# A change to a kernel

A Trainium2 kernel in raw Bass. Each change is traced through the code before it is run; then its result is given, and at the end why.

## The inputs

From the reference program:

~~~python
D_MODEL = 1024
BATCH = 1
SEQ = 512
DEPTH = 1
CTX_LEN = 256
GRID_W = 64
EPS = 1e-6
N_ATTN_HEADS = 8
ATTN_DH = 64
ATTN_DV = 2 * ATTN_DH
ATTN_QK_DIM = N_ATTN_HEADS * 2 * ATTN_DH
ATTN_V_DIM = N_ATTN_HEADS * ATTN_DV
ATTN_SCALE = ATTN_DH ** -0.5
ATTN_QBLOCK = 128
ROPE_THETA = 10000.0
ROPE_AXIS_DIM = ATTN_DH // 2
D_SSD = D_MODEL
SSD_HEADDIM = 64
SSD_HEADS = D_SSD // SSD_HEADDIM
SSD_GROUPS = 4
SSD_HPG = SSD_HEADS // SSD_GROUPS
SSD_STATE = 128
SSD_CONV_W = 3
SSD_CHUNK = 64
XBC_DIM = D_SSD + 2 * SSD_GROUPS * SSD_STATE
IN_SPLITS = (ATTN_QK_DIM, 2 * ATTN_QK_DIM, 2 * ATTN_QK_DIM + ATTN_V_DIM, 2 * ATTN_QK_DIM + ATTN_V_DIM + D_SSD, 2 * ATTN_QK_DIM + ATTN_V_DIM + D_SSD + XBC_DIM, 2 * ATTN_QK_DIM + ATTN_V_DIM + D_SSD + XBC_DIM + 2 * SSD_HEADS)
IN_COLS = IN_SPLITS[-1] + 2 * D_MODEL
N_EXPERTS = 64
EXPERT_FF = 256
SHARED_FF = 256
TOP_K = 8
N_EXPERT_GROUPS = 8
TOPK_GROUPS = 4
ROUTED_SCALE = 2.5
MOE_BLOCK = 128
DEPTH_2 = 2
HEAD_DIM = 64
def setup_inputs(seed=0):
    out = dict(first_inputs(seed))
    for name, value in second_inputs(seed + 1).items():
        if name != "x":
            out[name + "_2"] = value
    return out
def setup_inputs(seed=0):
    import zlib
    import numpy as np
    out = dict(_drawn_inputs(seed))
    spreads = {}
    factors = {'lam_k2': 2.92, 'd_skip': 2.817, 'conv_b_2': 4.95}
    for name, (base, spread) in spreads.items():
        noise = np.random.default_rng([zlib.crc32(name.encode()), seed]).standard_normal(out[name].shape)
        drawn = base * np.exp(spread * noise) if base else spread * noise
        out[name] = jnp.asarray(drawn.astype(out[name].dtype))
    for name, factor in factors.items():
        out[name] = (out[name] * factor).astype(out[name].dtype)
    return out
~~~

## The kernel

This version passes the check below. Parts that the changes do not touch are left out, as marked.

~~~python
import itertools
import numpy as np
import concourse.bass as bass
from concourse import mybir
from contextlib import ExitStack
F32 = mybir.dt.float32
ACT = mybir.ActivationFunctionType
ALU = mybir.AluOpType
AX = mybir.AxisListType.X
P = 128
D = 1024
KD = D // P
SEQ = 512
NT = SEQ // P
CTX = 256
# ... lines 16 to 20 left out
RAW_SLOTS, PART = 4, 2048
class Link:
    def __init__(self, sem):
        self.sem, self.n = sem, 0
# ... lines 25 to 35 left out
class Chip:
# ... lines 37 to 41 left out
        self.ps = ctx.enter_context(nc.psum_tensor("banks", [P, 8, GW], F32))
        self.x = self.sb(ctx, "x_tok", [P, NT, D])
        self.hT = self.sb(ctx, "hT", [P, KD, SEQ])
        self.ident = self.sb(ctx, "ident", [P, P])
# ... lines 46 to 67 left out
    def over(self, tensor, name, shape, dt, skip=0):
# ... lines 69 to 73 left out
    def sem(self, name):
        self.uid += 1
        s = self.nc.alloc_semaphore(f"{name}_{self.uid}")
        self.sems.append(s)
        return s
# ... lines 79 to 86 left out
    for parts in tiles:
# ... lines 88 to 90 left out
        for at, k, w, src in parts:
# ... lines 92 to 111 left out
class SplitRing:
# ... lines 113 to 121 left out
        self.kept, self.settled = None, False
# ... lines 123 to 128 left out
        self.parts = [bufs[0:2], bufs[2:4]]
# ... lines 130 to 132 left out
    def load(self, sp, tiles):
        tiles, self.early = tiles[self.early:], 0
        for parts in tiles:
# ... lines 136 to 141 left out
            at = 0
# ... lines 143 to 325 left out
def project_residual(c, w, K, lhs, gain_b, pair=None, f=None, spare=(), x_back=None):
# ... lines 327 to 329 left out
    with ExitStack() as s:
# ... lines 331 to 341 left out
        copied = c.sem("pr_copied")
# ... lines 343 to 352 left out
        def _(pe):
            for i, hf in tiles:
# ... lines 355 to 359 left out
                for t in range(NT):
                    tok = slice(t * P, (t + 1) * P)
                    for j in range(n):
                        at = 4 * (i % 2) + j
# ... lines 364 to 421 left out
B_HEADS = 16
# ... lines 423 to 426 left out
def attention(c, units):
    nc = c.nc
    U = len(units)
    with ExitStack() as s:
# ... lines 431 to 433 left out
        scored = c.sem("at_scored")
# ... lines 435 to 438 left out
        copied = c.sem("at_copied")
# ... lines 440 to 508 left out
def project_heads(c, jobs, src, ahead=None, given=None, spare=(), scratch=None, pool_work=None, beside=None, tables=None, late=None, first=None):
# ... lines 510 to 514 left out
    with ExitStack() as s:
        parts = given or (c.sb(s, "src_high", [P, KD, SEQ], F32R), c.sb(s, "src_low", [P, KD, SEQ], F32R))
# ... lines 517 to 630 left out
class Rows:
# ... lines 632 to 638 left out
    def root(self, c, pool, t):
        at = slice(t, t + 1)
# ... lines 641 to 644 left out
class Turn:
    def __init__(self, c, row, xg, rs, rooted, banks, high, low):
        self.row, self.xg, self.rs, self.rooted, self.banks, self.high, self.low = row, xg, rs, rooted, banks, high, low
# ... lines 648 to 665 left out
    def high_out(self, c, act, t):
        for h in range(2):
            act.wait_ge(self.turned, 2 * t + h + 1)
            c.nc.scalar.activation(self.high(t, h), self.half(c, t, h), ACT.Copy).then_inc(self.highs, 1)
# ... lines 670 to 673 left out
class Residual:
# ... lines 675 to 691 left out
    def root(self, c, pool, t):
        at = slice(t, t + 1)
        pool.wait_ge(self.squared, t + 1)
        c.nc.gpsimd.tensor_scalar(self.mean[:, at], self.mean[:, at], EPS, None, ALU.add).then_inc(self.lifted, 1)
        pool.wait_ge(self.lifted, t + 1)
        c.nc.gpsimd.tensor_tensor(self.rs[:, at], self.mean[:, at], c.half[:, 0:1], ALU.pow).then_inc(self.rooted, 1)
# ... lines 698 to 820 left out
def ffn(c, l, big, src, gain, next_rows, ahead, early, store):
    nc, t = c.nc, c.t
    w_up, w_down = t["w_up_2"][l], t["w_down_2"][l]
    with ExitStack() as s:
# ... lines 825 to 898 left out
        def _(act):
            def lhs_part(i):
# ... lines 901 to 906 left out
                nc.scalar.activation(parts_of(i)[0], gT[:, first:first + n], ACT.Copy).then_inc(lhs_high, 1)
# ... lines 908 to 1003 left out
class ForgetBeside:
# ... lines 1005 to 1009 left out
    def sp(self, sp):
        t, fx = self.t, self.fx
        sp.dma_start(fx.tri[:, 0], t["tri"][0]).then_inc(self.landed, 16)
        sp.dma_start(fx.tri[:, 1], t["tri"][4]).then_inc(self.landed, 16)
        sp.dma_start(fx.tri[:, 2], t["causal"]).then_inc(self.landed, 16)
        sp.dma_start(self.bf[:], t["b_f_2"].unsqueeze(0).to_broadcast([P, B_HEADS])).then_inc(self.landed, 16)
        sp.dma_start(fx.pick[:], t["pick"]).then_inc(self.landed, 16)
# ... lines 1017 to 1025 left out
    def act(self, act, i):
# ... lines 1027 to 1032 left out
        if i == 9:
            act.wait_ge(self.summed, 1)
            c.nc.scalar.activation(fx.chigh[:], c.ps[0:3 * B_HEADS, 4], ACT.Copy).then_inc(self.parted, 1)
# ... lines 1036 to 1056 left out
class FoxRoom:
# ... lines 1058 to 1065 left out
        self.pick, self.pick_r = c.over(c.gate, "minus_head_plain", [P, B_HEADS, P], F32), c.over(c.gate, "minus_head", [P, B_HEADS, P], F32R)
# ... lines 1067 to 1072 left out
        self.tri = c.over(rows, "triangles", [P, 3, P], F32, D + SEQ)
        self.prepared, self.cleared = c.sem("fox_prepared"), c.sem("fox_cleared")
    def more(self, c):
        at = c.split.highs % 2
        small, lent = c.split.kept[2 - 2 * at:4 - 2 * at]
# ... lines 1078 to 1104 left out
def fox(c, t, room):
# ... lines 1106 to 1111 left out
    with ExitStack() as s:
        nm = c.sb(s, "minus_max", [P, 4])
        l = c.sb(s, "sums", [P, PB])
        scored = c.sem("fox_scored")
# ... lines 1116 to 1119 left out
        copied = c.sem("fox_copied")
# ... lines 1121 to 1130 left out
        def _(pool):
# ... lines 1132 to 1134 left out
            for f in range(2, KD):
                pool.wait_ge(scored, 8 * (f - 1))
                room.prepare(c, pool, f)
        @block.tensor
        def _(pe):
            for n in range(U + 5):
                if n < U:
# ... lines 1142 to 1154 left out
                    nc.tensor.matmul(c.ps[:, n % 4, i * P:W], room.ident_r[:], room.causal_r[:], start=False, stop=True).then_inc(scored, 1)
                if 0 <= n - 3 < U:
                    j = n - 3
                    pe.wait_ge(normed, j + 1)
                    if j >= 2:
                        pe.wait_ge(copied, j - 1)
# ... lines 1161 to 1164 left out
                if j >= 0 and j % NT == NT - 1:
                    h = j // NT
                    f, half = divmod(h, 2)
                    pe.wait_ge(copied, j + 1)
# ... lines 1169 to 1175 left out
        def _(act):
            for n in range(U + 6):
# ... lines 1178 to 1184 left out
                if 0 <= n - 3 < U:
# ... lines 1186 to 1190 left out
                    nc.scalar.activation(pT[:, NT * (h % 2):NT * (h % 2) + i + 1, i * P:(i + 1) * P],
                                         c.ps[:, 4 + j % 2, 0:(i + 1) * P].rearrange("p (b n) -> p b n", n=P), ACT.Copy).then_inc(copied, 1)
                j = n - 6
                if j >= 0 and j % 8 == 7:
                    f = j // 8
                    act.wait_ge(headed, 2 * f + 2)
                    nc.scalar.activation(oT[0][:, f], c.ps[:, 6 + f % 2], ACT.Copy).then_inc(highed, 1)
# ... lines 1198 to 1200 left out
        def _(dve):
            for n in range(U + 7):
                if n < U:
                    dve.wait_ge(scored, n + 1)
                    if n >= 4:
                        dve.wait_ge(expd, n - 3)
                    nc.vector.tensor_reduce(nm[:, n % 4:n % 4 + 1], scores(n), AX, ALU.max, negate=True).then_inc(maxed, 1)
# ... lines 1208 to 1222 left out
def dilated_out(c, s, o, m, l, pair, tiles):
# ... lines 1224 to 1242 left out
    def _(act):
# ... lines 1244 to 1247 left out
        for cc in range(4):
            for h in range(2):
                act.wait_ge(turned, 2 * cc + h + 1)
                nc.scalar.activation(dst(0, cc, h), bank(cc, h), ACT.Copy).then_inc(highs, 1)
    @block.vector
    def _(dve):
        g = lambda i: lse[:, :, 4 * i:4 * i + 4]
        L = lambda ins: c.vlink(dve, ins)
# ... lines 1256 to 1259 left out
        nc.vector.tensor_tensor(lse[:].rearrange("p t (g h) -> p t g h", g=3), lse[:].rearrange("p t (g h) -> p t g h", g=3),
                                top[:].unsqueeze(2).to_broadcast([P, NT, 3, 4]), ALU.subtract).then_inc(ready, 1)
# ... lines 1262 to 1269 left out
        for cc in range(4):
            oc = o[:, cc].rearrange("p (h d) -> p h d", d=DH)
            nc.vector.tensor_tensor(oc, oc, lse[:, cc].unsqueeze(2).to_broadcast([P, A_HEADS, DH]), ALU.mult).then_inc(mixed, 1)
# ... lines 1273 to 1287 left out
def block2(c, out, y_dram, acc):
    nc, t = c.nc, c.t
    gains = t["norm_gains_2"]
    def row(sp, dst, src, landed):
        sp.dma_start(dst, src.to_broadcast([P, D])).then_inc(landed, 16)
# ... lines 1293 to 1296 left out
    with ExitStack() as s2:
        kept = [c.over(acc, f"weight_part{i}", [P, PART], F32R, i * PART) for i in range(2)]
        kept += [c.sb(s2, f"weight_part{i}", [P, PART], F32R) for i in range(2, 4)]
        c.split.kept = kept if c.split.highs % 2 else kept[2:4] + kept[0:2]
# ... lines 1301 to 1322 left out
        with ExitStack() as s:
# ... lines 1324 to 1326 left out
            with ExitStack() as sa:
# ... lines 1328 to 1333 left out
                mask = c.sb(sa, "diagonal_masks", [P, 2, P])
# ... lines 1335 to 1338 left out
                def masks(sp):
                    sp.dma_start(band[:], t["band"].rearrange("a p n -> p a n")).then_inc(landed, 16)
                    sp.dma_start(mask[:], t["diag"].rearrange("a p n -> p a n")).then_inc(landed, 16)
# ... lines 1342 to 1433 left out
        c.split.kept = None
def constants():
# ... lines 1436 to 1445 left out
    pick = np.zeros((P, B_HEADS, P))
# ... lines 1447 to 1480 left out
SSD_H, SSD_G, SSD_P = 16, 4, 64
TC = NC + NT
# ... lines 1483 to 1505 left out
COND, ADA_B, PRE_MIX, PRE_FFN, SSD_GAIN, TAPS, CONV_B, SUBLN = 0, 16, 64, 72, 80, 88, 136, 152
COLUMNS = 153
def front(c, h, hc, low, lowc, lam, cond, subln, ssd_gain, yT, xt, btok, bT, cT, taps, bias, loads, conv_first):
    nc, t = c.nc, c.t
    flat = lambda a: a[:].rearrange("p a b -> p (a b)")
    with ExitStack() as s:
# ... lines 1512 to 1550 left out
        def _(sp):
# ... lines 1552 to 1557 left out
            sp.dma_start(c.ident[:], t["ident"]).then_inc(ident_in, 16)
# ... lines 1559 to 1564 left out
            sp.dma_start(lv, t["lambdas"].unsqueeze(0).to_broadcast([P, 4, 64])).then_inc(lambda_in, 16)
# ... lines 1566 to 1612 left out
        def _(act):
# ... lines 1614 to 1617 left out
            def take(i):
                act.wait_ge(turned, 2 * i + 2)
                nc.scalar.activation(place(i, 1), bank(i, 1), ACT.Copy).then_inc(taken_a, 1)
# ... lines 1621 to 1656 left out
        def _(dve):
# ... lines 1658 to 1671 left out
            def column(i):
                kind, half = 1 - i % 2, i // 2
                m = mcol[half][:, i % 2]
                at = ADA_B + 8 * kind + 4 * half
# ... lines 1676 to 1684 left out
            def parts(k):
# ... lines 1686 to 1731 left out
            nc.vector.reduce_sum(le[:, 0:1], lp[:, 0], AX).then_inc(lamd, 1)
            nc.vector.reduce_sum(le[:, 1:2], lp[:, 1], AX).then_inc(lamd, 1)
# ... lines 1734 to 1744 left out
def ssd(c, s0, w_in, h, hc, xt, yT, first):
# ... lines 1746 to 1752 left out
    tri = c.sb(s0, "triangles", [P, 5, P])
    LE, GT, GE, LT, ONES = range(5)
# ... lines 1755 to 1758 left out
    with ExitStack() as s:
        btok = c.sb(s, "B_tokens", [P, TC, SSD_G * P])
        with ExitStack() as b:
# ... lines 1762 to 1767 left out
            def loads(sp, landed):
                sp.dma_start(arow[:], t["a_log"].rearrange("a d h -> a (d h)").to_broadcast([P, 2 * SSD_H])).then_inc(landed, 16)
                sp.dma_start(dbias[:], t["dt_bias"].rearrange("a d h -> a (d h)").to_broadcast([P, 2 * SSD_H])).then_inc(landed, 16)
                sp.dma_start(tri[:], t["tri"].rearrange("a p n -> p a n")).then_inc(landed, 16)
                sp.dma_start(drow[:], t["d_skip"].to_broadcast([P, SSD_H])).then_inc(landed, 16)
# ... lines 1773 to 1775 left out
            with ExitStack() as bb:
# ... lines 1777 to 1789 left out
                def _(pe):
# ... lines 1791 to 1800 left out
                    for tile in range(TC):
                        bank, at = 1 + tile // 3, (tile % 3) * 6 * SSD_H
# ... lines 1803 to 1807 left out
                def _(act):
                    c.split.high(c, act)
                    nc.scalar.activation(arow[:], arow[:], ACT.Exp).then_inc(step, 1)
                    for n, (bank, a, z) in enumerate(((3, 0, CTX), (4, CTX, CTX + SEQ))):
                        act.wait_ge(across, n + 1)
                        nc.scalar.activation(raw[:, a:z], c.ps[0:2 * SSD_H, bank, 0:z - a], ACT.Copy).then_inc(rawed, 1)
# ... lines 1814 to 1821 left out
                def _(dve):
# ... lines 1823 to 1831 left out
                    nc.vector.tensor_tensor(da[:], dt[:], arow[:].unsqueeze(1).to_broadcast([P, TC, 32]), ALU.mult).then_inc(step, 1)
        c.split.kept = None
        with ExitStack() as b:
            wt = c.sb(b, "end_weights", [P, TC, 2 * SSD_H])
# ... lines 1836 to 1838 left out
            kept = c.sem("st_kept")
# ... lines 1840 to 1855 left out
            def _(pe):
                for i, (d, ch, _, _) in enumerate(plan):
                    pe.wait_ge(weighted, i + 1)
                    if i >= 2:
                        pe.wait_ge(kept, i - 1)
# ... lines 1861 to 1865 left out
            def _(dve):
# ... lines 1867 to 1869 left out
                def weigh(i):
# ... lines 1871 to 1873 left out
                    nc.vector.tensor_tensor(xw[:, i % 2].rearrange("p (h q) -> p h q", q=SSD_P), xt[:, ch].rearrange("p (h q) -> p h q", q=SSD_P),
                                            wt[:, ch, 16 * d:16 * d + 16].unsqueeze(2).to_broadcast([P, SSD_H, SSD_P]), ALU.mult).then_inc(weighted, 1)
                weigh(0)
                for i, (d, ch, to, frm) in enumerate(plan):
                    if i + 1 < len(plan):
                        weigh(i + 1)
                    if i >= 2:
                        dve.wait_ge(kept, i - 1)
                    new = hs[d][:, to]
                    psum = c.ps[:, 2 * (i % 2):2 * (i % 2) + 2].rearrange("p b n -> p (b n)")
                    if frm is None:
                        dve.wait_ge(outer, i + 1)
                        nc.vector.tensor_copy(new, psum).then_inc(kept, 1)
                    else:
# ... lines 1888 to 1890 left out
                        nc.vector.tensor_tensor(new, new, psum, ALU.add).then_inc(kept, 1)
                c.split.low_ahead(c, dve)
    with ExitStack() as s:
# ... lines 1894 to 1925 left out
        def _(pool):
            def root(j):
                at = slice(j, j + 1)
                pool.wait_ge(squared, j + 1)
                nc.gpsimd.tensor_scalar(rs[:, at], rs[:, at], EPS, None, ALU.add).then_inc(lifted, 1)
                pool.wait_ge(lifted, j + 1)
                nc.gpsimd.tensor_tensor(rs[:, at], rs[:, at], c.half[:, 0:1], ALU.pow).then_inc(rooted, 1)
# ... lines 1933 to 1948 left out
        def _(pe):
            for i in range(U + 1):
# ... lines 1951 to 1965 left out
                if i:
# ... lines 1967 to 1969 left out
                    for hd in range(HG):
                        at = slice(hd * SSD_P, (hd + 1) * SSD_P)
# ... lines 1972 to 2046 left out
    c.split.kept = None
# ... lines 2048 to 2054 left out
def conv_project(c, w_in, h, hc, xt, bT, cT, btok, taps, bias, scratch):
    nc = c.nc
    N = 16
    ALL = CTX + SEQ
    parts = lambda i: ((0, CTX), (CTX, ALL)) if i < 12 else ((CTX, ALL),)
    with ExitStack() as s:
# ... lines 2061 to 2103 left out
        def _(act):
            c.split.high(c, act)
            for i in range(N + 2):
# ... lines 2107 to 2120 left out
                if i and i - 1 < 12:
                    j = i - 1
                    act.wait_ge(turned, j + 1)
                    nc.scalar.activation(tokens(j, 4, 6), c.ps[:, 5 + 2 * (j % 2), 0:2 * P].rearrange("p (t n) -> p t n", n=P), ACT.Copy).then_inc(taken_a, 1)
# ... lines 2125 to 2145 left out
def diff_attention(c, w_in, h, hc, lam, oT, gcol):
    nc, t = c.nc, c.t
    ALL = CTX + SEQ
    with ExitStack() as s:
        o = c.sb(s, "heads_out", [P, NT, D])
        ss = c.sb(s, "sum_squares", [P, NT, 8])
        with ExitStack() as sa:
# ... lines 2153 to 2158 left out
            for hh in range(2):
                with ExitStack() as sh:
# ... lines 2161 to 2163 left out
                    parts = list(zip(h, hc))
# ... lines 2165 to 2200 left out
        with ExitStack() as b:
# ... lines 2202 to 2204 left out
            def _(pool):
                pool.wait_ge(step, 1)
                nc.gpsimd.tensor_tensor(ss[:], ss[:], c.half[:].unsqueeze(1).to_broadcast([P, NT, 8]), ALU.pow).then_inc(step, 1)
# ... lines 2208 to 2216 left out
def diff_units(c, hh, qT, qp, kh, kl, v, o, ss, lam, scratch):
    nc = c.nc
    ALL = CTX + SEQ
# ... lines 2220 to 2222 left out
    with ExitStack() as s:
# ... lines 2224 to 2231 left out
        scored = c.sem("du_scored")
# ... lines 2233 to 2236 left out
        copied = c.sem("du_copied")
# ... lines 2238 to 2243 left out
        def _(pool):
            for i, (tile, h) in enumerate(units):
                if i >= 2:
                    pool.wait_ge(scored, i - 1)
# ... lines 2248 to 2256 left out
        def _(pe):
# ... lines 2258 to 2266 left out
            for i in range(U + 3):
# ... lines 2268 to 2280 left out
                if j >= 0:
                    h = units[j][1]
                    pe.wait_ge(copied, j + 1)
# ... lines 2284 to 2286 left out
                if i < U:
                    score(i, 1, ((0, 256), (256, ALL))).then_inc(scored, 1)
        @block.scalar
        def _(act):
            for i in range(1, U + 3):
                j, e = i - 3, i - 1
                if j >= 0:
# ... lines 2294 to 2296 left out
                    nc.scalar.activation(prT[:, j % 2].rearrange("p t n -> p (t n)"), c.ps[:, 6:8].rearrange("p b n -> p (b n)")[:, 0:ALL], ACT.Copy).then_inc(copied, 1)
# ... lines 2298 to 2313 left out
        def _(dve):
            L = lambda ins: c.vlink(dve, ins)
            for i in range(1, U + 2):
                e, k = i - 1, i - 2
                if e < U:
                    dve.wait_ge(scored, e + 1)
                    if e >= 2:
                        dve.wait_ge(expd, 2 * (e - 1))
                    nc.vector.tensor_reduce(mx[:, e % 2], scores(e).rearrange("p (m n) -> p m n", n=ALL), AX, ALU.max, negate=True).then_inc(maxed, 1)
# ... lines 2323 to 2334 left out
def merge(c, w_in, h, yT, oT, spare, cond):
    nc, t = c.nc, c.t
    with ExitStack() as s:
        mT = c.sb(s, "mergedT", [P, KD, SEQ])
        x_back = c.sem("x_back")
        with ExitStack() as b:
# ... lines 2341 to 2343 left out
            sg = c.sb(b, "sigmoids", [P, 2, SEQ])
# ... lines 2345 to 2362 left out
            def _(pool):
                for j in range(STEPS):
                    if j == 2:
                        for i, kind in enumerate((2, 5)):
                            nc.gpsimd.dma_start(c.gate[:, i], t["b_ada"][:, kind * D:(kind + 1) * D].to_broadcast([P, D])).then_inc(bias_in, 16)
# ... lines 2368 to 2371 left out
                for i, name in enumerate(("g_post_mix", "g_post_ffn")):
                    nc.gpsimd.dma_start(stage[i], t[name].to_broadcast([P, D])).then_inc(post_in, 16)
# ... lines 2374 to 2404 left out
            def _(act):
                c.split.high(c, act)
                for i in range(KD):
# ... lines 2408 to 2412 left out
                    nc.scalar.activation(sg[:].rearrange("p v n -> p (v n)"), c.ps[:, 4 * (i % 2):4 * (i % 2) + 2].rearrange("p b n -> p (b n)"),
                                         ACT.Sigmoid).then_inc(sigd, 1)
            @block.vector
            def _(dve):
# ... lines 2417 to 2448 left out
                for i in range(KD):
# ... lines 2450 to 2467 left out
                    nc.vector.tensor_tensor(tmp[:], c.ps[:, b0 + 3], sg[:, 1], ALU.mult)
                    L(nc.vector.tensor_tensor(mT[:, i], c.ps[:, b0 + 2], sg[:, 0], ALU.mult))
# ... lines 2470 to 2473 left out
EXPERTS, TOP_K, GROUPS, TOP_GROUPS, EF = 64, 8, 8, 4, 256
ROUTED_SCALE = 2.5
MOST_LATER = SEQ * TOP_K // P
MOST_BLOCKS = MOST_LATER + EXPERTS
TABLE = MOST_BLOCKS + 8
SKIPPED = 1 << 20
PICKED = -3e30
def moe(c, acc):
# ... lines 2482 to 2484 left out
    y_dram = nc.dram_tensor("expert_rows", (SEQ * TOP_K, D), F32, kind="Internal").ap()
    with ExitStack() as s:
        experts(c, s, h_dram, table, y_dram, acc)
    return y_dram
def experts(c, s, h_dram, table, y_dram, acc):
    nc, t = c.nc, c.t
    gate_w, up_w, down_w = (t[n][0] for n in ("w_e_gate", "w_e_up", "w_e_down"))
    by_slot = table.rearrange("(p b) w -> p b w", p=P)
# ... lines 2493 to 2498 stand in the diff
    lent_r = c.rounded(lent)
    used = [0]
    def carve(shape, dt=F32, parts=P, at=None):
        n = int(np.prod(shape))
        if at is None:
            at = used[0]
            used[0] += n
            assert used[0] <= 5632
        flat = lent[0:parts, at:at + n]
        if dt != F32:
            flat = flat.bitcast(dt)
        if len(shape) == 1:
            return flat
        names = "abc"[:len(shape)]
        return flat.rearrange(f"p ({' '.join(names)}) -> p {' '.join(names)}", **{k: v for k, v in zip(names, shape)})
    y = [lent[:, p * D:(p + 1) * D] for p in range(2)]
    x_low = [lent_r[:, (2 + p) * D:(3 + p) * D].rearrange("p (k n) -> p k n", n=P) for p in range(2)]
    sl, hid = ([lent[:, (at + p) * EF:(at + p + 1) * EF] for p in range(2)] for at in (16, 18))
    hid_low = [lent_r[:, (20 + p) * EF:(21 + p) * EF].rearrange("p (k n) -> p k n", n=P) for p in range(2)]
    tri = carve([3, P])
    bias, small, iota = carve([E]), carve([64 + 8]), carve([TABLE])
    init = carve([TABLE, 4], I32)
    pay = carve([NT, TOP_K, 4], I32)
    sg, sel, mask, key, wt, dest = (carve([NT, E]) for _ in range(6))
    top = carve([NT * GROUPS, 8])
    gs = carve([NT, GROUPS])
    tot, cnt, nbw, over, start = carve([NT]), carve([4], parts=E), carve([P], parts=E), carve([TABLE], parts=E), carve([E])
    got = carve([2, NT, TOP_K])
# ... lines 2527 to 2533 stand in the diff
    pair, equal = squared(pair), squared(equal)
    erow = c.sb(s, "block_expert", [1, TABLE], I32)
    count = c.sb(s, "block_count", [1, 1], I32)
    gu_more = c.sb(s, "gate_up", [P, KD * GW])
    d_more = c.sb(s, "down", [P, 2 * D])
    halved = lambda flat: [flat[:, i * flat.shape[1] // 2:(i + 1) * flat.shape[1] // 2] for i in range(2)]
    flat3 = lambda a: a[:].rearrange("p a n -> p (a n)")
# ... lines 2541 to 2545 left out
    wd = [as_d(a) for a in [d_more[:]] + halved(flat3(c.hT))]
    wd_low = [as_d(a) for a in [c.rounded(d_more)[:]] + halved(flat3(c.rounded(c.hT)))]
    router = ring[0][:, 0:KD * E].rearrange("p (k n) -> p k n", n=E)
    sh_down_w = as_d(ring[0][:, KD * E:KD * E + 2 * D])
# ... lines 2550 to 2552 left out
    sh_up_in, sh_down_in = c.sem("sh_up_in"), c.sem("sh_down_in")
    def load_gate_up(sp, n):
        i = n % SETS
        for v, (w, sem) in enumerate(((gate_w, gate_in), (up_w, up_in))):
# ... lines 2557 to 2559 left out
    def ahead(sp):
        sp.dma_start(router, cols(t["w_router"][0], 0, E)).then_inc(landed, 16)
        for i, m in enumerate((0, 3, 4)):
            sp.dma_start(tri[:, i], t["tri"][m]).then_inc(landed, 16)
        sp.dma_start(bias, t["router_bias"].to_broadcast([P, E])).then_inc(landed, 16)
        sp.dma_start(pay, t["payload"]).then_inc(landed, 16)
        sp.dma_start(small, t["rank"].to_broadcast([P, 72])).then_inc(landed, 16)
        sp.dma_start(iota, t["blocks"].to_broadcast([P, TABLE])).then_inc(landed, 16)
        sp.dma_start(init, t["table"].rearrange("(p n) w -> p n w", p=P)).then_inc(landed, 16)
        for v, name in enumerate(("w_sh_gate", "w_sh_up")):
            sp.dma_start(sh_up_w[:, v], cols(t[name][0], 0, EF)).then_inc(sh_up_in, 16)
# ... lines 2571 to 2575 left out
    norm_transpose(c, c.x, NT, [(lambda k, tile: c.hT[:, k, tile * P:(tile + 1) * P],
# ... lines 2577 to 2579 left out
    sh_silu, sh_hid = sh[:, 0:2], sh[:, 2:4]
    gu_high = [as_gu(flat3(a)) for a in (c.sb(s, "gate_up_high", [P, 2 * KD, EF], F32R), c.rounded(ht))]
    wd_high = [as_d(flat3(a)) for a in (c.sb(s, "down_high", [P, 2, D], F32R), c.rounded(sh))]
    tab = c.sb(s, "block_rows", [P, N, 4], I32)
    fetch = two("fetch_rows", [P, 4], I32)
    give = two("give_rows", [P, 4], I32)
    xg = two("gathered", [P, D])
    x_all = two("gatheredT", [P, KD, P])
# ... lines 2588 to 2594 stand in the diff
    tabled, cleared = c.sem("rows_in"), c.sem("gathered_cleared")
    gathered, scattered = sems("gathered"), sems("scattered")
    gu_rounded, gu_parted, d_rounded, d_parted = c.sem("gate_up_rounded"), c.sem("gate_up_parted"), c.sem("down_rounded"), c.sem("down_parted")
    x_turned, x_rounded, x_parted = c.sem("x_turned"), c.sem("x_rounded"), c.sem("x_parted")
    up_done, silud, gated = c.sem("up_done"), c.sem("silued"), c.sem("gated")
    hid_turned, hid_rounded, hid_parted = c.sem("hid_turned"), c.sem("hid_rounded"), c.sem("hid_parted")
    down_done, y_ready = c.sem("down_done"), c.sem("y_ready")
# ... lines 2602 to 2606 left out
    with ExitStack() as sb:
# ... lines 2608 to 2612 left out
        def _(sp):
# ... lines 2614 to 2628 left out
            for tile in range(NT):
                sp.wait_ge(copied, 2 * tile + 2)
# ... lines 2631 to 2666 left out
        def _(pool):
# ... lines 2668 to 2672 left out
            def scatter(n):
                pool.wait_ge(y_ready, n + 1)
                nc.gpsimd.indirect_dma_start(y_dram, bass.IndirectOffsetOnAxis(tab[:, n, 2:3], 0), y[n % 2][:], None,
                                             bounds_check=SEQ * TOP_K - 1, oob_is_err=False).then_inc(scattered[n % 2], 16)
# ... lines 2677 to 2682 left out
            for tile in range(NT):
                pool.wait_ge(filled, tile + 1)
                for r in range(TOP_K):
                    nc.gpsimd.indirect_dma_start(table, bass.IndirectOffsetOnAxis(desti[:, tile, r:r + 1], 0), pay[:, tile, r], None).then_inc(sent, 16)
            pool.wait_ge(sent, 16 * NT * TOP_K)
# ... lines 2688 to 2714 left out
            with pool.Fori(0, n, 2) as i:
# ... lines 2716 to 2723 left out
                for p in range(2):
# ... lines 2725 to 2727 left out
                    nc.gpsimd.indirect_dma_start(y_dram, bass.IndirectOffsetOnAxis(give[p][:, 2:3], 0), y[p][:], None,
                                                 bounds_check=SEQ * TOP_K - 1, oob_is_err=False).then_inc(l_scattered[p], 16)
# ... lines 2730 to 2740 left out
        def _(pe):
# ... lines 2742 to 2745 left out
            def turn_x(p):
                for k in range(KD):
                    last = nc.tensor.transpose(c.ps[:, 5 + k // 4, (k % 4) * P:(k % 4 + 1) * P], xg[p][:, k * P:(k + 1) * P], c.ident[:])
                return last
            def turn_hid(p):
                for k in range(2):
                    last = nc.tensor.transpose(c.ps[:, 2, k * P:(k + 1) * P], hid[p][:, k * P:(k + 1) * P], c.ident[:])
# ... lines 2753 to 2789 stand in the diff
            shared_up(1, 1, range(KD)).then_inc(sh_up, 1)
            pe.wait_ge(sh_down_in, 16)
            pe.wait_ge(sh_gated, 2)
            for tile in range(NT):
                if tile == 2:
                    pe.wait_ge(listed, 1)
                if tile == 3:
                    pe.wait_ge(evicted, 1)
                for hf in range(2):
                    for k in range(2):
                        last = mm1(c.ps[:, (2, 4, 6, 2)[tile] + hf], sh_hid[:, k, tile * P:(tile + 1) * P], sh_down_w[:, k, hf * GW:(hf + 1) * GW], start=k == 0, stop=k == 1)
# ... lines 2801 to 2851 left out
            with pe.Fori(0, n, 2) as i:
                for p in range(2):
# ... lines 2854 to 2857 left out
                    for k in range(KD):
                        last = nc.tensor.matmul(c.ps[:, p], x_all[p][:, k], gu[lset[p]][:, :, k], start=k == 0, stop=k == KD - 1)
# ... lines 2860 to 2876 left out
        def _(act):
            x_bank = c.ps[:, 5:7].rearrange("p b (k n) -> p (b k) n", n=P)
            y_bank = c.ps[:, 3:5].rearrange("p b n -> p (b n)")
            def round_gate_up(n):
# ... lines 2881 to 2883 left out
                for v, landed in enumerate((gate_in, up_in)):
                    act.wait_ge(landed[i], 16 * (n // SETS + 1))
                    nc.scalar.activation(gu_high[n % 2][:, v], gu[i][:, v], ACT.Copy).then_inc(gu_rounded, 1)
            def round_down(n):
# ... lines 2888 to 2890 left out
                nc.scalar.activation(wd_high[n % 2][:], wd[n % SETS], ACT.Copy).then_inc(d_rounded, 1)
            def round_x(n):
                act.wait_ge(x_turned, n + 1)
                if n >= 2:
                    act.wait_ge(up_done, n - 1)
                nc.scalar.activation(x_high[n % 2][:], x_bank, ACT.Copy).then_inc(x_rounded, 1)
            def round_hid(n):
                act.wait_ge(hid_turned, n + 1)
                if n >= 2:
                    act.wait_ge(down_done, n - 1)
# ... lines 2901 to 2911 stand in the diff
                nc.scalar.activation(sh_silu[:, f], c.ps[:, 2 + 2 * f], ACT.Silu).then_inc(sh_silud, 1)
            for tile in range(NT):
                act.wait_ge(sh_down, tile + 1)
                b = (2, 4, 6, 2)[tile]
                nc.scalar.activation(acc[:, tile], c.ps[:, b:b + 2].rearrange("p b n -> p (b n)"), ACT.Copy).then_inc(evicted, 1)
            act.wait_ge(stored, 16 * NT)
            act.wait_ge(tabled, 16)
            for n in range(2):
                round_x(n)
            for n in range(N + 1):
# ... lines 2922 to 2933 left out
                if n:
# ... lines 2935 to 2938 left out
                    nc.scalar.activation(y[m % 2][:], y_bank, ACT.Copy, scale=tab[:, m, 1:2].bitcast(F32)).then_inc(y_ready, 1)
            def x_left_half(p):
                nc.scalar.activation(x_all[p][:, 0:4], c.ps[:, 5].rearrange("p (k n) -> p k n", n=P), ACT.Copy).then_inc(l_x_left[p], 2)
# ... lines 2942 to 2951 left out
            with act.Fori(0, n, 2) as i:
# ... lines 2953 to 2956 left out
                for p in range(2):
# ... lines 2958 to 2962 left out
                    nc.scalar.activation(y[p][:], y_bank, ACT.Copy, scale=give[p][:, 1:2].bitcast(F32)).then_inc(l_y_ready[p], 2)
        @block.vector
        def _(dve):
# ... lines 2966 to 2979 left out
            dve.wait_ge(scored, 1)
            L(V.tensor_tensor(sel, sg, bias.unsqueeze(1).to_broadcast([P, NT, E]), ALU.add))
# ... lines 2982 to 2985 left out
            for tile in range(NT):
                other = gs[:, tile].unsqueeze(1).to_broadcast([P, GROUPS, GROUPS])
                own = gs[:, tile].unsqueeze(2).to_broadcast([P, GROUPS, GROUPS])
                V.tensor_tensor(pair[:, tile], other, own, ALU.is_gt)
                ins = V.tensor_tensor(equal[:, tile], other, own, ALU.is_equal)
            L(ins)
            earlier = small[:, 0:64].rearrange("p (i j) -> p i j", j=GROUPS)
# ... lines 2993 to 2996 left out
            L(V.tensor_reduce(gs, pair, AX, ALU.add))
            L(V.tensor_scalar(gs, gs, float(TOP_GROUPS), None, ALU.is_lt))
            for tile in range(NT):
                ins = V.tensor_tensor(per_group(sel[:, tile]), per_group(sel[:, tile]), gs[:, tile].unsqueeze(2).to_broadcast([P, GROUPS, 8]), ALU.mult)
            L(ins)
            L(V.tensor_scalar(gs, gs, -1.0, -NEG, ALU.add, ALU.mult))
            for tile in range(NT):
                ins = V.tensor_tensor(per_group(sel[:, tile]), per_group(sel[:, tile]), gs[:, tile].unsqueeze(2).to_broadcast([P, GROUPS, 8]), ALU.add)
            L(ins)
            for tile in range(NT):
                ins = V.max(top[:, tile], sel[:, tile])
            L(ins)
            for tile in range(NT):
                ins = V.match_replace(mask[:, tile], top[:, tile], sel[:, tile], PICKED)
# ... lines 3011 to 3032 stand in the diff
            L(V.scalar_tensor_tensor(nth, rank, float(2 * P), late, ALU.is_ge, ALU.add))
            L(V.scalar_tensor_tensor(nth, rank, float(3 * P), nth, ALU.is_ge, ALU.add))
# ... lines 3035 to 3057 stand in the diff
            dve.wait_ge(numbered, 1)
            L(V.tensor_scalar(nrow, c.ps[0:1, 7, 0:TABLE], float(E - 1), None, ALU.min))
            L(V.tensor_copy(erow[:], nrow))
            L(V.tensor_reduce(nrow[:, 0:1], c.ps[0:1, 0, 5 * E:6 * E], AX, ALU.max))
            L(V.tensor_scalar(even[:, 0:TABLE // 2], iota[0:1, 0:TABLE:2], nrow[:, 0:1], None, ALU.is_lt))
            L(V.tensor_reduce(nrow[:, 1:2], even[:, 0:TABLE // 2], AX, ALU.add))
            L(V.tensor_scalar(nrow[:, 2:3], nrow[:, 1:2], 1.0, 2.0, ALU.max, ALU.mult))
# ... lines 3065 to 3085 left out
            def x_right_half(p):
                nc.vector.tensor_copy(x_all[p][:, 4:8], c.ps[:, 6].rearrange("p (k n) -> p k n", n=P)).then_inc(l_x_right[p], 2)
# ... lines 3088 to 3107 left out
def combine_norm(c, y_dram, acc, turn, rows, load_row, ahead, room):
    nc = c.nc
    HALF = TOP_K // 2
    with ExitStack() as s:
        got = c.sb(s, "expert_rows", [P, 4, HALF, D])
# ... lines 3113 to 3121 left out
        src = y_dram.rearrange("(t p r) d -> t p r d", p=P, r=TOP_K)
# ... lines 3123 to 3125 left out
        def _(sp):
            for t in range(NT):
                for half in range(2):
# ... lines 3129 to 3133 left out
                    sp.dma_start(got[:, u % 4], src[t][:, half * HALF:(half + 1) * HALF]).then_inc(landed[u % 4], 16)
# ... lines 3135 to 3138 left out
        def _(pe):
            def add(t):
# ... lines 3141 to 3143 left out
                r = got[:, (2 * t) % 4]
                for hf in range(2):
                    cut = slice(hf * GW, (hf + 1) * GW)
                    out = c.ps[:, 2 * (t % 2) + hf]
                    nc.tensor.matmul(out, c.ident[:], acc[:, t, cut], start=True, stop=False)
                    for n in range(HALF):
                        last = nc.tensor.matmul(out, c.ident[:], r[:, n, cut], start=False, stop=n == HALF - 1)
# ... lines 3151 to 3190 left out
        def _(pool):
            def root(t):
                at = slice(t, t + 1)
                pool.wait_ge(squared, t + 1)
                nc.gpsimd.tensor_scalar(mean[:, at], mean[:, at], EPS, None, ALU.add).then_inc(lifted, 1)
                pool.wait_ge(lifted, t + 1)
                nc.gpsimd.tensor_tensor(rs[:, at], mean[:, at], c.half[:, 0:1], ALU.pow).then_inc(rooted, 1)
# ... lines 3198 to 3201 left out
        def _(dve):
# ... lines 3203 to 3208 left out
            def total(t):
                dve.wait_ge(summed, t + 1)
                dve.wait_ge(halved, t + 1)
                nc.vector.tensor_tensor(acc[:, t], got[:, (2 * t + 1) % 4, 0], sums(t), ALU.add).then_inc(totalled, 1)
# ... lines 3213 to 3262 left out
def laid_out(inputs):
    f = {k: np.asarray(v, dtype=np.float32) for k, v in inputs.items()}
    by_column = lambda a: a.reshape(-1, P).T
    parts = [np.stack([f["c"][0].reshape(KD, P).T, f["c_ctx"].reshape(KD, P).T], -1).reshape(P, 2 * KD), by_column(f["b_ada"][0]),
# ... lines 3267 to 3288 left out
~~~

## The check

Each version is built for the chip and then run in the instruction-level simulator with its race detector on. The run must end, and the outputs must be finite and agree with the reference within bounds. A version can fail by a data race, a semaphore race, a deadlock, NaN or inf, wrong values, a read of memory that it has not written, or a refusal by the build. The simulator fills memory that was never written with NaN and refuses most reads of bytes that still belong to an earlier tile.

## Change 1, to the kernel above

~~~diff
--- before.py
+++ after.py
@@ -2493,6 +2493,7 @@
     N = E = EXPERTS
     SETS = 3
     LE, LT, ONES = range(3)
+    TURNED_AT = (6, 4, 2, 6)
     two = lambda name, shape, dt=F32: [c.sb(s, f"{name}{p}", shape, dt) for p in range(2)]
     sems = lambda name, n=2: [c.sem(f"{name}{p}") for p in range(n)]
     lent = c.sb(s, "lent", [P, 5632])
@@ -2527,7 +2528,8 @@
     desti = carve([NT, TOP_K], I32)
     nrow, even = carve([TABLE], parts=1), carve([TABLE], parts=1)
     at = used[0]
-    pick = carve([3, TOP_K, E])
+    pick = carve([2, TOP_K, E])
+    by_expert = carve([SEQ], parts=E)
     pair, equal = carve([NT, GROUPS * GROUPS], at=at), carve([NT, GROUPS * GROUPS], at=at + 256)
     late, nth = carve([NT, E], at=at + 512), carve([NT, E], at=at + 768)
     squared = lambda a: a.rearrange("p t (i j) -> p t i j", j=GROUPS)
@@ -2588,7 +2590,9 @@
     x_high = [c.rounded(a) for a in x_all]
     hid_all = two("hiddenT", [P, 2, P])
     hid_high = [c.rounded(a) for a in hid_all]
+    chosen_at = [x_all[tile // 2][:, 4 * (tile % 2):4 * (tile % 2) + 4].rearrange("p k n -> p (k n)").rearrange("p (j e) -> p j e", e=E) for tile in range(NT)]
     logits, scored, turned, copied, stored = (c.sem(f"ro_{n}") for n in ("logits", "scored", "turned", "copied", "stored"))
+    kept, logits_turned, ranked = c.sem("ro_logits_kept"), c.sem("ro_logits_turned"), c.sem("ro_ranked")
     chosen, counted, blocked, summed, compared, numbered = (c.sem(f"ro_{n}") for n in ("chosen", "counted", "blocked", "summed", "compared", "numbered"))
     filled, sent, listed = c.sem("ro_filled"), c.sem("ro_sent"), c.sem("ro_listed")
     sh_up, sh_silud, sh_gated, sh_down, evicted = (c.sem(f"sh_{n}") for n in ("up", "silu", "gated", "down", "evicted"))
@@ -2753,37 +2757,40 @@
                 return last
             mm1 = nc.tensor.matmul
             pe.wait_ge(landed, 144)
+            for k in range(KD):
+                last = mm1(c.ps[0:E, 0], router[:, k], c.hT[:, k], start=k == 0, stop=k == KD - 1)
+            last.then_inc(logits, 1)
+            pe.wait_ge(kept, 1)
             for tile in range(NT):
+                last = nc.tensor.transpose(c.ps[:, 1, tile * E:(tile + 1) * E], by_expert[:, tile * P:(tile + 1) * P], c.ident[0:E, 0:E])
+            last.then_inc(logits_turned, 1)
+            for tile in range(NT):
+                if tile == 3:
+                    pe.wait_ge(copied, 2)
                 for k in range(KD):
-                    last = mm1(c.ps[:, 0, tile * E:(tile + 1) * E], c.hT[:, k, tile * P:(tile + 1) * P], router[:, k], start=k == 0, stop=k == KD - 1)
-            last.then_inc(logits, 1)
-            for tile in range(NT):
-                if tile:
-                    pe.wait_ge(copied, 2 * tile)
-                for k in range(KD):
-                    last = nc.tensor.transpose(c.ps[:, 6 + k // 4, (k % 4) * P:(k % 4 + 1) * P], c.hT[:, k, tile * P:(tile + 1) * P], c.ident[:])
+                    last = nc.tensor.transpose(c.ps[:, TURNED_AT[tile] + k // 4, (k % 4) * P:(k % 4 + 1) * P], c.hT[:, k, tile * P:(tile + 1) * P], c.ident[:])
                 last.then_inc(turned, 1)
             def shared_up(f, v, ks):
                 for k in ks:
                     last = mm1(c.ps[:, 2 + 2 * f + v], sh_up_w[:, v, k, f * P:(f + 1) * P], c.hT[:, k], start=k == 0, stop=k == KD - 1)
                 return last
             pe.wait_ge(chosen, 1)
-            for tile in range(NT):
-                for j in range(tile + 1):
-                    mm1(c.ps[:, 1, tile * E:(tile + 1) * E], tri[:, LT if j == tile else ONES], mask[:, j], start=j == 0, stop=j == tile)
             for j in range(NT):
-                last = mm1(c.ps[0:E, 1, NT * E:NT * E + 1], mask[:, j], tri[:, ONES, 0:1], start=j == 0, stop=j == NT - 1)
+                last = mm1(c.ps[0:E, 0, 7 * E:7 * E + 1], mask[:, j], tri[:, ONES, 0:1], start=j == 0, stop=j == NT - 1)
             last.then_inc(counted, 1)
-            pe.wait_ge(sh_up_in, 32)
-            shared_up(0, 0, range(0, 2))
+            last = mm1(c.ps[:, 1, 0:NT * E], tri[:, LT], mask.rearrange("p t e -> p (t e)"), start=True, stop=False)
+            for j in range(NT - 1):
+                last = mm1(c.ps[:, 1, (j + 1) * E:NT * E], tri[:, ONES], mask[:, j].unsqueeze(1).to_broadcast([P, NT - 1 - j, E]), start=False, stop=j == NT - 2)
+            last.then_inc(ranked, 1)
             pe.wait_ge(blocked, 1)
-            pe.wait_ge(scored, 1)
             mm1(c.ps[:, 0, 4 * E:5 * E], nbw, tri[0:E, LT, 0:E], start=True, stop=True)
             mm1(c.ps[:, 0, 5 * E:6 * E], nbw, tri[0:E, ONES, 0:E], start=True, stop=True)
             mm1(c.ps[0:E, 0, 6 * E:6 * E + 1], tri[0:E, LE, 0:E], nbw[:, 0:1], start=True, stop=True).then_inc(summed, 1)
+            pe.wait_ge(sh_up_in, 32)
+            pe.wait_ge(copied, 2 * NT)
+            shared_up(0, 0, range(0, 2))
             shared_up(0, 0, range(2, KD))
             pe.wait_ge(compared, 1)
-            pe.wait_ge(copied, 2 * NT)
             mm1(c.ps[0:1, 7, 0:TABLE], tri[0:E, ONES, 0:1], over, start=True, stop=True).then_inc(numbered, 1)
             shared_up(0, 1, range(KD)).then_inc(sh_up, 1)
             shared_up(1, 0, range(KD))
@@ -2901,11 +2908,13 @@
                 nc.scalar.activation(hid_high[n % 2][:], c.ps[:, 2, 0:2 * P].rearrange("p (k n) -> p k n", n=P), ACT.Copy).then_inc(hid_rounded, 1)
             by_row = ht[:].rearrange("p t (r q) -> p t q r", r=KD)
             act.wait_ge(logits, 1)
-            nc.scalar.activation(sg.rearrange("p t e -> p (t e)"), c.ps[:, 0, 0:NT * E], ACT.Sigmoid).then_inc(scored, 1)
+            nc.scalar.activation(by_expert, c.ps[0:E, 0], ACT.Copy).then_inc(kept, 1)
+            act.wait_ge(logits_turned, 1)
+            nc.scalar.activation(sg.rearrange("p t e -> p (t e)"), c.ps[:, 1, 0:NT * E], ACT.Sigmoid).then_inc(scored, 1)
             for tile in range(NT):
                 act.wait_ge(turned, tile + 1)
                 for b in range(2):
-                    nc.scalar.activation(by_row[:, tile, b * 64:(b + 1) * 64], c.ps[:, 6 + b].rearrange("p (q r) -> p q r", r=KD), ACT.Copy).then_inc(copied, 1)
+                    nc.scalar.activation(by_row[:, tile, b * 64:(b + 1) * 64], c.ps[:, TURNED_AT[tile] + b].rearrange("p (q r) -> p q r", r=KD), ACT.Copy).then_inc(copied, 1)
             round_gate_up(0)
             for f in range(2):
                 act.wait_ge(sh_up, f + 1)
@@ -3011,22 +3020,17 @@
             L(ins)
             V.tensor_scalar(mask, mask, 0.5 * (PICKED + NEG), None, ALU.is_lt).then_inc(chosen, 1)
             dve.wait_ge(chosen, 1)
-            L(V.tensor_tensor(wt, sg, mask, ALU.mult))
-            L(V.tensor_reduce(tot, wt, AX, ALU.add))
-            L(V.reciprocal(tot, tot))
-            L(V.tensor_scalar(tot, tot, ROUTED_SCALE, None, ALU.mult))
-            L(V.tensor_tensor(wt, wt, tot.unsqueeze(2).to_broadcast([P, NT, E]), ALU.mult))
             for tile in range(NT):
                 ins = V.tensor_tensor_scan(key[:, tile], tri[:, ONES, 0:E], mask[:, tile], 0.0, ALU.mult, ALU.add)
             L(ins)
             L(V.tensor_tensor(key, key, mask, ALU.mult))
             dve.wait_ge(counted, 1)
-            L(V.tensor_copy(cnt[:, 0:1], c.ps[0:E, 1, NT * E:NT * E + 1]))
+            L(V.tensor_copy(cnt[:, 0:1], c.ps[0:E, 0, 7 * E:7 * E + 1]))
             L(V.tensor_scalar(cnt[:, 1:2], cnt[:, 0:1], float(P), None, ALU.is_gt))
             for n in range(2, NT):
-                L(V.tensor_scalar(cnt[:, 2:3], cnt[:, 0:1], float(n * P), None, ALU.is_gt))
-                L(V.tensor_tensor(cnt[:, 1:2], cnt[:, 1:2], cnt[:, 2:3], ALU.add))
+                L(V.scalar_tensor_tensor(cnt[:, 1:2], cnt[:, 0:1], float(n * P), cnt[:, 1:2], ALU.is_gt, ALU.add))
             V.tensor_copy(nbw, cnt[:, 1:2].to_broadcast([E, P])).then_inc(blocked, 1)
+            dve.wait_ge(ranked, 1)
             rank = c.ps[:, 1, 0:NT * E].rearrange("p (t e) -> p t e", e=E)
             V.tensor_scalar(dest, rank, float(TABLE), None, ALU.mult)
             L(V.tensor_scalar(late, rank, float(P), None, ALU.is_ge))
@@ -3035,23 +3039,30 @@
             L(V.scalar_tensor_tensor(dest, nth, float(1 - P * TABLE), dest, ALU.mult, ALU.add))
             L(V.tensor_tensor(dest, dest, iota[:, 0:E].unsqueeze(1).to_broadcast([P, NT, E]), ALU.add))
             dve.wait_ge(summed, 1)
-            L(V.tensor_copy(cnt[:, 3:4], c.ps[0:E, 0, 6 * E:6 * E + 1]))
-            V.tensor_scalar(over, iota[0:E], cnt[:, 3:4], None, ALU.is_ge).then_inc(compared, 1)
             L(V.scalar_tensor_tensor(start, c.ps[:, 0, 4 * E:5 * E], float(E - 1), iota[:, 0:E], ALU.add, ALU.subtract))
             L(V.tensor_tensor(late, late, start.unsqueeze(1).to_broadcast([P, NT, E]), ALU.mult))
             L(V.tensor_tensor(dest, dest, late, ALU.add))
+            L(V.tensor_tensor(wt, sg, mask, ALU.mult))
+            L(V.tensor_reduce(tot, wt, AX, ALU.add))
+            L(V.reciprocal(tot, tot))
+            L(V.tensor_scalar(tot, tot, ROUTED_SCALE, None, ALU.mult))
+            L(V.tensor_tensor(wt, wt, tot.unsqueeze(2).to_broadcast([P, NT, E]), ALU.mult))
             def pick_tile(tile):
                 wide = lambda a: a[:, tile].unsqueeze(1).to_broadcast([P, TOP_K, E])
-                L(V.tensor_tensor(pick[:, 0], wide(key), small[:, 64:72].unsqueeze(2).to_broadcast([P, TOP_K, E]), ALU.is_equal))
-                V.tensor_tensor(pick[:, 1], pick[:, 0], wide(dest), ALU.mult)
-                L(V.tensor_tensor(pick[:, 2], pick[:, 0], wide(wt), ALU.mult))
-                L(V.tensor_reduce(got[:, :, tile], pick[:, 1:3], AX, ALU.add))
+                at = chosen_at[tile]
+                L(V.tensor_tensor(at, wide(key), small[:, 64:72].unsqueeze(2).to_broadcast([P, TOP_K, E]), ALU.is_equal))
+                V.tensor_tensor(pick[:, 0], at, wide(dest), ALU.mult)
+                L(V.tensor_tensor(pick[:, 1], at, wide(wt), ALU.mult))
+                L(V.tensor_reduce(got[:, :, tile], pick, AX, ALU.add))
                 V.tensor_copy(desti[:, tile], got[:, 0, tile])
                 V.tensor_copy(pay.bitcast(F32)[:, tile, :, 1], got[:, 1, tile]).then_inc(filled, 1)
             def shared_gate(f):
                 dve.wait_ge(sh_silud, f + 1)
                 V.tensor_tensor(sh_hid[:, f], sh_silu[:, f], c.ps[:, 3 + 2 * f], ALU.mult).then_inc(sh_gated, 1)
-            for tile in range(3):
+            pick_tile(0)
+            L(V.tensor_copy(cnt[:, 3:4], c.ps[0:E, 0, 6 * E:6 * E + 1]))
+            V.tensor_scalar(over, iota[0:E], cnt[:, 3:4], None, ALU.is_ge).then_inc(compared, 1)
+            for tile in range(1, 3):
                 pick_tile(tile)
             shared_gate(0)
             pick_tile(3)
~~~

### Trace

1. The diff, in order.
- `TURNED_AT = (6, 4, 2, 6)` sets the PSUM banks of the row transposes.
- `pick` shrinks from [3,8,64] to [2,8,64]; `by_expert` [512] on 64 partitions is carved after it.
- `chosen_at` views `x_all[0..1]` as four [8,64] scratch pieces; new semaphores are `kept`, `logits_turned`, `ranked`.
- PE: logits are formed expert-major in bank 0, then turned into bank 1. Transposes use `TURNED_AT`, counts move to bank 0 column 448, rank becomes four wide matmuls, and the waits move.
- ACT: adds the `by_expert` copy; sigmoid reads bank 1; copies follow `TURNED_AT`.
- DVE: `wt` work moves later, counting is fused, a `ranked` wait is added, `pick_tile` uses `chosen_at`, and `compared` comes after `pick_tile(0)`.

2. Does the carving still fit? Old `pick` took 1536 words. New `pick` takes 1024 and `by_expert` 512, again 1536, so `used[0]` is unchanged. `pair` and `equal` lie at at..at+511, `late` at +512, `nth` at +768, and `by_expert` at +1024..1535. It overlaps neither those nor `pick`.

3. Is the logits matmul legal? `router[:, k]` is [128,64] stationary and `c.hT[:, k]` is [128,512] moving. The output `c.ps[0:E, 0]` is [64,512], exactly one 2 KiB bank, the limit the Trainium skill gives. The k=0 trip has start, k=7 has stop and increments `logits`. ACT waits for it, copies [64,512] to `by_expert` and increments `kept`. PE waits `kept` before its transposes. Each takes [64,128] with `c.ident[0:E, 0:E]` and gives [128,64] at columns 0, 64, 128, 192 of bank 1. The values are the old token-major logits.

4. Are banks 0 and 1 reused safely? Bank 0 is next written by the count matmul, after `kept` and `chosen`. Bank 1 is next written by rank, after `chosen`. DVE increments that only after `scored`, which follows ACT's sigmoid read. So the removed `pe.wait_ge(scored, 1)` is covered by `chosen`.

5. Transposes: tile 0 goes to banks 6,7, tile 1 to 4,5, tile 2 to 2,3, and tile 3 to 6,7 again. Before tile 3, `pe.wait_ge(copied, 2)` needs ACT's two copies of tile 0, which read both banks. ACT reaches them after `logits_turned`, already incremented, and `turned` 1. No cycle arises. `shared_up(0, 0, ...)` first writes bank 2 after `pe.wait_ge(copied, 2 * NT)`, that is 8, all copies. The bank 7 `numbered` matmul follows the same wait in queue order. SP's `copied` thresholds 2, 4, 6, 8 still match the order of the copies.

6. Counts: column 7*64 = 448 of bank 0 gets four accumulating matmuls, then `counted`. DVE copies it and increments `blocked` before PE writes columns 256..384 of that bank. The later start flags clear bits, not data, and the count has been read. Meanwhile PE's rank work is in bank 1, so DVE's count read does not share a bank with it.

7. Rank: is the accumulation right? The first matmul, with start, puts the LT product for every tile on columns 0..255. Then j=0 adds ONES times mask 0 on 64..255, j=1 on 128..255, and j=2 on 192..255. Tile 3 thus receives masks 0, 1, 2 plus its own LT part; tile 0 only its own. Bits set by the first matmul make the rest add. The narrower final matmul leaves columns 0..63 without a stop; the skill's PSUM page reports that `last_mm` has no observable effect. Fox also stops on `i * P:W` inside a wider bank. The broadcast operand is a moving [128,3-j,64] with a zero step, against a flat output of the same count; the loop's `gu[lset[p]][:, :, k]` also uses a 3-D moving operand with a flat output. DVE reads bank 1 only after `dve.wait_ge(ranked, 1)`.

8. Fused count: (`cnt0` > nP) + `cnt1` for n = 2, 3 repeats the old sum. The in-place single column with an `L` link matches the printed form used for `nth`.

9. Deferred weights: `sg` and `mask` are still intact, since each has its own carve and nothing between writes them. `wt` finishes under `L` before `pick_tile(0)`. `late` and `nth` share words with `pick[:, 1]`, but the last read of `late` is the linked `dest` add, before the first pick.

10. `pick_tile`: [128,8,64] equality goes to `chosen_at`, whose slice [128,4,128] flattens to 512 words. Products go to `pick[:, 0]` and `pick[:, 1]`, and the reduction over `pick` [128,2,8,64] gives [128,2,8]. All four pieces are disjoint: halves of `x_all[0]`, then of `x_all[1]`. The next tile overwrites `pick` only after the linked reduction.

11. Can the `x_all` scratch meet `x_high`, the same bytes? ACT's `round_x(0)` waits `tabled` and `x_turned`. The printed chain starts at DVE's `filled` for all four tiles, then Pool's `sent` total and the table. The lines from there to the gathers are left out, but the gather needs indices from that table. DVE's `filled` follows the last read of `chosen_at`. Any alias of `x_all` in unseen lines cannot be judged.

12. Deadlock: DVE gives `blocked` on `counted`, and PE gives `summed`. DVE runs through `pick_tile(0)` to `compared` without needing `sh_up`. PE's added waits there are `sh_up_in` (loads) and `copied` 8, which ACT supplies before its `sh_up` wait. PE then takes `compared`, issues `numbered`, and raises `sh_up`; ACT raises `sh_silud`; DVE's `shared_gate(0)`, after tiles 1 and 2, proceeds. The late `cnt[:, 3:4]` read finds bank 0 column 384 unchanged, as the printed PE lines after `summed` write banks 2 and up until expert work, which needs the table.

13. Weighing: no fault follows from the printed lines. The riskiest new access is the `x_all` scratch, closed by the `filled` to `sent` dependence before `round_x`; second is the wide rank sum, closed by `ranked` and the start bits. A pass is forecast.

Verdict before the run: it passes the check (chance of passing: 86 in 100).

### Result

The version passed the check. It also gave the right result on a Trainium2 chip.

## Why change 1 passed

A near version failed with a data race:

~~~text
PsumBankConflict: PSUM bank conflict (core 0): PE WRITE(banks) and the earlier Activation READ(banks) both use PSUM bank 7, partitions 0-31, and nothing orders them: the earlier instruction is Activation instruction #486 and engine PE is only synchronized with Activation instructions through #480.
Prior Instruction I-13777 : ACT Activation out=[dt.float32@h_tokens_268_set+3136:[[4096, 128], [1, 64], [128, 8]]] in=[dt.float32@banks_set+3584:[[4096, 128], [1, 512]], 0, 1, 0] func=ActivationFunctionType.Copy  update:S[ro_copied_292]++1
[cut]
~~~

From that version to this one:

~~~diff
--- before.py
+++ after.py
@@ -2777,5 +2777,5 @@
             pe.wait_ge(chosen, 1)
             for j in range(NT):
-                last = mm1(c.ps[0:E, 7, 0:1], mask[:, j], tri[:, ONES, 0:1], start=j == 0, stop=j == NT - 1)
+                last = mm1(c.ps[0:E, 0, 7 * E:7 * E + 1], mask[:, j], tri[:, ONES, 0:1], start=j == 0, stop=j == NT - 1)
             last.then_inc(counted, 1)
             last = mm1(c.ps[:, 1, 0:NT * E], tri[:, LT], mask.rearrange("p t e -> p (t e)"), start=True, stop=False)
@@ -3026,5 +3026,5 @@
             L(V.tensor_tensor(key, key, mask, ALU.mult))
             dve.wait_ge(counted, 1)
-            L(V.tensor_copy(cnt[:, 0:1], c.ps[0:E, 7, 0:1]))
+            L(V.tensor_copy(cnt[:, 0:1], c.ps[0:E, 0, 7 * E:7 * E + 1]))
             L(V.tensor_scalar(cnt[:, 1:2], cnt[:, 0:1], float(P), None, ALU.is_gt))
             for n in range(2, NT):
~~~

The easiest place to break was the home of the expert counts. After `pe.wait_ge(chosen, 1)`, PE has waited for only two `copied` increments, by `if tile == 3: pe.wait_ge(copied, 2)`. `chosen` depends on `scored`, which ACT increments before its row copies, so it orders none of them.

The near version put the counts at `c.ps[0:E, 7, 0:1]`. The message names ACT #486 reading bank 7. Its output offset 3136 is 3·1024 + 64, the second copy of tile 3, and input offset 3584 is 7·512. `TURNED_AT` sends that tile to banks 6 and 7. PE was synchronized only through #480, six activations earlier, which fits two of eight copies.

The passing line writes `c.ps[0:E, 0, 7 * E:7 * E + 1]`. ACT's read of bank 0 increments `kept`, and `pe.wait_ge(kept, 1)` precedes the matmul. DVE reads column 448 before `blocked`, and PE writes bank 0 again only after `pe.wait_ge(blocked, 1)`. Bank 7 is next written by `numbered`, after `pe.wait_ge(copied, 2 * NT)`.

The rule, in the message and in the Trainium skill's PSUM page, is that different engines' accesses to one bank and quadrant need ordering; that disjoint columns do not help is the skill page's addition. The skill page reports such overlaps as collisions on trn2; no chip run of the near version is shown.

The trace in hindsight. The forecast was right. Steps 4 and 5 decided it: `kept` frees bank 0 before the counts, and `copied` 8 precedes the later writes to banks 2 and 7. The trace did not ask which other banks, such as bank 7, would have been unsafe for the counts.

Step 7 understates at "leaves columns 0..63 without a stop": the only matmul with stop is j = 2, on 192..255, so columns 0..191 lack one. Step 12 is loose at "PE's added waits": `sh_up_in` and `copied` 8 both stood in the old code and were moved.

Step 11 rested partly on left-out lines; the pass settles, for the simulator's check, the doubt over aliases of `x_all`, and likewise the broadcast operand of step 7.

To carry over. When a change parks a small matmul result in a PSUM bank that another engine still evacuates, count which of that engine's reads the writer has waited for: an earlier semaphore from the same engine does not cover its later reads, and a free column in the bank does not help.
